# A change to a kernel

A Trainium2 kernel in Tile for eight cores. Each change is traced through the code before it is run; then its result is given, and at the end why.

## The inputs

From the reference program:

~~~python
D_MODEL = 1024
BATCH = 1
SEQ = 1024
DEPTH = 1
CHUNK = 64
D_MIX = D_MODEL
HEAD_DIM = 64
SGU_WIDTH = D_MIX // 4
SGU_HEADS = SGU_WIDTH // HEAD_DIM
SGU_BLOCK = 128
S5_WIDTH = D_MIX // 4
S5_GROUP = 16
S5_N_GROUPS = S5_WIDTH // S5_GROUP
S5_STATE = 64
S5_DT_MIN = 0.001
S5_DT_MAX = 0.1
ATTN_WIDTH = D_MIX // 2
ATTN_HEADS = ATTN_WIDTH // HEAD_DIM
BAND_CHUNKS = 9
BAND = BAND_CHUNKS * CHUNK
MAX_REL = 256
IN_COLS = 2 * SGU_WIDTH + S5_WIDTH + 3 * ATTN_WIDTH
OUT_NORM_GROUP = 64
N_EXPERT_GROUPS = 4
EXPERTS_PER_GROUP = 4
N_EXPERTS = N_EXPERT_GROUPS * EXPERTS_PER_GROUP
TOP_K = 2
D_EXPERT = D_MODEL // 4
EPS = 1e-6
NEG_INF = -1e30
kernel_name = "hybrid_chunk_causal_parallel_heads_hmoe"
~~~

The reference program's inputs, by name, type and shape, before any split over the cores:

~~~text
x: bfloat16 [1, 1024, 1024]
norm_mix: bfloat16 [1, 1024]
w_in: bfloat16 [1, 1024, 2304]
sgu_norm: bfloat16 [1, 256]
sgu_w: bfloat16 [1, 4, 128, 128]
sgu_b: bfloat16 [1, 4, 128]
s5_lambda_re: bfloat16 [1, 16, 64]
s5_lambda_im: bfloat16 [1, 16, 64]
s5_log_dt: bfloat16 [1, 16]
s5_b_re: bfloat16 [1, 16, 64, 16]
s5_b_im: bfloat16 [1, 16, 64, 16]
s5_c_re: bfloat16 [1, 16, 16, 64]
s5_c_im: bfloat16 [1, 16, 16, 64]
s5_d: bfloat16 [1, 256]
s5_glu_w: bfloat16 [1, 256, 256]
s5_glu_b: bfloat16 [1, 256]
q_norm: bfloat16 [1, 64]
k_norm: bfloat16 [1, 64]
rel_bias: bfloat16 [1, 8, 513]
out_norm: bfloat16 [1, 1024]
w_out: bfloat16 [1, 1024, 1024]
norm_ffn: bfloat16 [1, 1024]
router_group_w: bfloat16 [1, 1024, 4]
router_group_b: bfloat16 [1, 4]
router_expert_w: bfloat16 [1, 4, 1024, 4]
router_expert_b: bfloat16 [1, 4, 4]
w_gate: bfloat16 [1, 16, 1024, 256]
w_up: bfloat16 [1, 16, 1024, 256]
w_down: bfloat16 [1, 16, 256, 1024]
~~~

## The kernel

This version passes the check below. Parts that the changes do not touch are left out, as marked.

~~~python
import ml_dtypes
import numpy as np
import concourse.bass as bass
from concourse import mybir
from concourse.libnrt import CoreAddress, get_dma_mask_from_physical, logical_to_physical_core_id
G8 = [list(range(8))]
BF = mybir.dt.bfloat16
F16 = mybir.dt.float16
F32 = mybir.dt.float32
U32 = mybir.dt.uint32
A = mybir.AluOpType
ACT = mybir.ActivationFunctionType
X = mybir.AxisListType.X
EPS = 1e-6
CAP = 64
def input_shard_spec():
    c8 = ("core_a", "core_b", "hbm")
    s = {"rel_bias": (None, c8, None)}
    for k in ("s5_lambda_re", "s5_lambda_im"):
        s[k] = (None, c8, None)
    s["s5_log_dt"] = (None, c8)
    for k in ("s5_b_re", "s5_b_im", "s5_c_re", "s5_c_im"):
        s[k] = (None, c8, None, None)
    s["s5_d"] = (None, c8)
    return s
def _const_table():
    t = np.zeros((128, 1160), np.float32)
    i = np.arange(128)
    t[:, 0:128] = np.eye(128)
    t[:, 128:256] = np.eye(128)[::-1]
    t[:, 256:384] = (i[:, None] <= i[None, :])
    t[:, 384:644] = np.arange(260)[None, :]
    for e in range(4):
        t[e, 644 + 128 * e:644 + 128 * (e + 1)] = 1.0
    return t.astype(ml_dtypes.bfloat16)
def kernel(tc, ins, outs):
    nc = tc.nc
    out = outs[0]
    V, S, T, GP, SP = nc.vector, nc.scalar, nc.tensor, nc.gpsimd, nc.sync
    from contextlib import ExitStack
    with ExitStack() as es:
        E = mybir.EngineType
        es.enter_context(tc.manual_schedule(engines={E.SP, E.PE, E.DVE, E.Activation, E.Pool}))
        pool = es.enter_context(tc.tile_pool(name="sb", bufs=1))
        work = es.enter_context(tc.tile_pool(name="wk", bufs=2))
        psum = es.enter_context(tc.tile_pool(name="ps", bufs=1, space=bass.MemoryType.PSUM))
        def one(shape, dt, name="pone"):
            return psum.tile(shape, dt, name=name, tag="one", bufs=4)
        def big(shape, dt, name="pbig"):
            return psum.tile(shape, dt, name=name, tag="big", bufs=2)
        def sb(shape, dt, name, tag=None):
            return pool.tile(shape, dt, name=name, tag=tag or name)
        cst = sb([128, 1160], BF, "cst")
        ct = nc.inline_tensor(_const_table(), name="ctab")
        ident, J, UT, iota = cst[:, 0:128], cst[:, 128:256], cst[:, 256:384], cst[:, 384:640]
        iota1 = cst[:, 385:641]
        s5p = sb([128, 4], BF, "s5p")
        rows = sb([32, 128], BF, "rows")
        pid = SP.partition_id()
        xown = sb([128, 1024], BF, "xown")
        SP.dma_start(out=xown[:], in_=ins["x"][0, bass.ds(pid * 128, 128), :])
        S.dma_start(out=cst[:, 0:256], in_=ct[:, 0:256])
        S.dma_start(out=rows[0:8, :], in_=ins["norm_mix"][0].rearrange("(k p) -> k p", p=128))
        S.dma_start(out=rows[8:16, :], in_=ins["norm_ffn"][0].rearrange("(k p) -> k p", p=128))
        GP.dma_start(out=s5p[:, 0:1], in_=ins["s5_lambda_re"][0].rearrange("g p -> (g p)").unsqueeze(1))
        GP.dma_start(out=s5p[:, 1:2], in_=ins["s5_lambda_im"][0].rearrange("g p -> (g p)").unsqueeze(1))
        for g in range(2):
            GP.dma_start(out=s5p[64 * g:64 * g + 64, 2:3], in_=ins["s5_log_dt"][0, g:g + 1].partition_broadcast(64))
        crow = sb([128, 128], BF, "crow", "Pm")
        GP.dma_start(out=crow[:], in_=ct[:, 384:512])
        erow = sb([1, 1024], BF, "erow", "uv")
        GP.dma_start(out=erow[:, 0:384], in_=ins["rel_bias"][0, 0:1, 129:513])
        w_in = ins["w_in"]
        wraw = sb([128, 8, 224], BF, "wraw")
        for c0, n, base, step in ((0, 64, 768, 64), (64, 64, 1280, 64), (128, 64, 1792, 64), (192, 32, 512, 32)):
            SP.dma_start(out=wraw[:, :, c0:c0 + n],
                         in_=w_in[0, :, bass.ds(pid * step + base, n)].rearrange("(k p) c -> p k c", p=128))
        def bcast_row(eng, name, ap, n):
            t = sb([128, n], BF, name)
            eng.dma_start(out=t[:], in_=ap.partition_broadcast(128))
            return t
        s5b = sb([128, 2, 16], BF, "s5b")
        s5c = sb([128, 2, 16], BF, "s5c")
        for q, nm in enumerate(("re", "im")):
            GP.dma_start(out=s5b[:, q, :], in_=ins["s5_b_" + nm][0].rearrange("g p h -> (g p) h"))
        qg = bcast_row(GP, "qg", ins["q_norm"][0], 64)
        kg = bcast_row(GP, "kg", ins["k_norm"][0], 64)
        nhalf = sb([128, 16], F32, "nhalf")
        GP.memset(nhalf[:], -0.5)
        def rsqrt_(ap):
            n = ap.free_size()
            GP.tensor_tensor(out=ap, in0=ap, in1=nhalf[:, 0:n].rearrange("p (a b) -> p a b", a=ap.shape[1])
                             if len(ap.shape) == 3 else nhalf[:, 0:n], op=A.pow)
        junk = sb([128, 1024], BF, "junk")
        xsf = sb([128, 514], F32, "xs")
        xs = xsf[:].bitcast(BF)
        xgf = sb([128, 8, 514], F32, "xg")
        xg = xgf[:].bitcast(BF)
        xoT = xs[:, 0:1024].rearrange("p (k t) -> p k t", t=128)
        GP.memset(xsf[:, 513:514], 0.0)
        pt = one([128, 8, 128], BF, "pt")
        for k in range(8):
            T.transpose(pt[:, k, :], xown[:, 128 * k:128 * (k + 1)], ident)
        S.activation(out=junk[:], in_=xown[:], func=ACT.Square, accum_out=xsf[:, 512:513])
        V.tensor_copy(out=xoT[:], in_=pt[:])
        with tc.collective(replica_groups=G8, shared_outs=[xgf[:]], sems=1) as cc:
            inc = cc.remote_dma_broadcast_einops(xgf[:], xsf[:], remote_sem=cc.sems[0], repeat="R p f -> S p R f")
            cc.wait_inc(cc.sems[0], inc, acquire=[xgf[:]])
        gate_ = sb([1, 4], BF, "gate_")
        SP.dma_start(out=gate_[:], in_=xg[0:1, 7, 0:4])
        wsgu = sb([128, 8, 512], BF, "wsgu")
        for k in range(2):
            SP.dma_start(out=wsgu[:, 4 * k:4 * k + 4, :], in_=w_in[0, 512 * k:512 * k + 512, 0:512].rearrange("(k p) c -> p k c", p=128))
        edram = nc.dram_tensor("edram", [1, 1024], BF)
        H = sb([128, 640], BF, "H")
        eap = edram[:, :]
        V.tensor_copy(out=erow[:, 384:1024], in_=erow[:, 383:384].broadcast_to([1, 640]))
        GP.dma_start(out=edram[:, :], in_=erow[:])
        SP.dma_start(out=H[:], in_=bass.AP(eap.tensor, 0, [[1, 128], [1, 640]]))
        s5d = sb([32, 1], BF, "s5d")
        sguw = sb([128, 4, 128], BF, "sguw")
        sgub_r = sb([4, 128], BF, "sgub_r")
        sgun = sb([128, 256], BF, "sgun")
        onorm = sb([128, 512], BF, "onorm")
        ohead = sb([128, 64], BF, "ohead")
        wr = sb([128, 8, 20], BF, "wr")
        wown = sb([128, 1024], BF, "wown", "late2")
        glub = sb([1, 256], BF, "glub")
        gluw = sb([128, 2, 256], BF, "gluw")
        rb = sb([128, 20], BF, "rb")
        loads = []
        for q, nm_ in enumerate(("re", "im")):
            for g in range(2):
                loads.append((s5c[64 * g:64 * g + 64, q, :], ins["s5_c_" + nm_][0, g].rearrange("h p -> p h")))
        loads += [
            (s5d[:], ins["s5_d"][0].unsqueeze(1)),
            (sguw[:], ins["sgu_w"][0].rearrange("h i j -> i h j")),
            (sgub_r[:], ins["sgu_b"][0]),
            (sgun[:], ins["sgu_norm"][0].partition_broadcast(128)),
            (onorm[:], ins["out_norm"][0, 0:512].partition_broadcast(128)),
            (ohead[:], ins["out_norm"][0, bass.ds(pid * 64 + 512, 64)].partition_broadcast(128)),
            (wr[:, :, 0:4], ins["router_group_w"][0].rearrange("(k p) g -> p k g", p=128)),
        ]
        for g in range(4):
            loads.append((wr[:, :, 4 + 4 * g:8 + 4 * g], ins["router_expert_w"][0, g].rearrange("(k p) e -> p k e", p=128)))
        loads += [
            (wown[:], ins["w_out"][0, bass.ds(pid * 128, 128), :]),
            (glub[:], ins["s5_glu_b"][0:1, :]),
            (gluw[:], ins["s5_glu_w"][0].rearrange("(k p) c -> p k c", p=128)),
# ... lines 150 to 153 left out
        def ld(n):
            for _ in range(n):
                if loads:
                    dst, src = loads.pop(0)
                    SP.dma_start(out=dst, in_=src, allow_slow_non_contiguous=True)
        wout = sb([128, 8, 1024], BF, "wout")
        paced = []
        for k in range(4):
            paced.append((wout[:, 2 * k:2 * k + 2, :], ins["w_out"][0, 256 * k:256 * (k + 1), :].rearrange("(k p) c -> p k c", p=128)))
        wg, wu, wd = [], [], []
        def weight(nm_, e, base):
            return ins[nm_][0, bass.ds(base + e, 1)].rearrange("o (k p) f -> p (o k) f", p=128)
        own = nc.s_assert_within(pid >> 1, 0, 3, skip_runtime_bounds_check_because="the core index is in range(8)") * 4
        for e in range(4):
            a = sb([128, 8, 256], BF, f"wg{e}")
            b = sb([128, 8, 256], BF, f"wu{e}")
            c = sb([128, 2, 1024], BF, f"wd{e}")
            paced.append((a[:], weight("w_gate", e, own)))
            paced.append((b[:], weight("w_up", e, own)))
            wg.append(a)
            wu.append(b)
            wd.append(c)
        for e in range(4):
            paced.append((wd[e][:], weight("w_down", e, own)))
        def pace(eng, n=1):
            for _ in range(n):
                if paced:
                    dst, src = paced.pop(0)
                    eng.memset(dst[0:1, 0, 0:1], 0.0)
                    SP.dma_start(out=dst, in_=src)
        gT = sb([128, 16], F32, "gT")
        pg = one([128, 16], BF, "pg")
        T.transpose(pg[:], rows[0:16, :], ident[0:16, 0:16])
        V.tensor_copy(out=gT[:], in_=pg[:])
        xog = sb([128, 8, 128], F16, "xog", "late")
        PR = sb([128, 2, 9], F32, "PR")
        GP.memset(PR[:, 0, 0:1], 1.0)
        GP.memset(PR[:, 1, 0:1], 0.0)
        SE = sb([128, 2, 8, 2, 16], F32, "SE")
        OE = sb([128, 2, 9, 2, 16], F32, "OE")
        BE = sb([128, 2, 2, 16], F32, "BE")
        GP.memset(SE[:], 0.0)
        GP.memset(OE[:], 0.0)
        GP.memset(BE[:], 0.0)
        Hs = sb([128, 2, 129], F32, "Hs")
        GP.memset(Hs[:, :, 0:1], 0.0)
        TM = sb([128, 2, 4, 32], F32, "TM")
        GP.memset(TM[:], 0.0)
        Vt = sb([128, 8, 65], F16, "Vt")
        GP.memset(Vt[:, :, 64:65], 1.0)
        GP.tensor_tensor(out=xog[:], in0=xoT[:], in1=gT[:, 0:8].unsqueeze(2).broadcast_to([128, 8, 128]), op=A.mult)
        vown, rown = sb([128, 1], F32, "vown"), sb([128, 1], F32, "rown")
        rhalf = sb([128, 1], F32, "rhalf")
        GP.tensor_scalar(out=vown[:], in0=xsf[:, 512:513], scalar1=1.0 / 1024, scalar2=EPS, op0=A.mult, op1=A.add)
        GP.tensor_tensor(out=rown[:], in0=vown[:], in1=nhalf[:, 0:1], op=A.pow)
        GP.tensor_scalar(out=rhalf[:], in0=rown[:], scalar1=0.5, scalar2=None, op0=A.mult)
        vx = sb([128, 8], F32, "vx")
        rstd = sb([128, 8], F32, "rstd")
        GP.tensor_scalar(out=vx[:].unsqueeze(2), in0=xgf[:, :, 512:513], scalar1=1.0 / 1024, scalar2=EPS, op0=A.mult, op1=A.add)
        GP.tensor_tensor(out=rstd[:], in0=vx[:], in1=nhalf[:, 0:8], op=A.pow)
        pf = sb([128, 4], F32, "pf")
        V.tensor_copy(out=pf[:, 0:3], in_=s5p[:, 0:3])
        sc = sb([128, 24], F32, "sc")
        def c1(j):
            return sc[:, j:j + 1]
        RM = 12582912.0
        P1 = 6.28125
        P2 = float(2 * np.pi - 6.28125)
        LIM = 3.1415925
        S.activation(out=c1(0), in_=pf[:, 2:3], func=ACT.Exp)
        V.tensor_tensor(out=c1(1), in0=pf[:, 0:1], in1=c1(0), op=A.mult)
        whi = sb([128, 8, 224], F16, "whi")
        wlo = sb([128, 8, 128], BF, "wlo")
        for k in range(8):
            S.activation(out=whi[:, k, :], in_=wraw[:, k, :], func=ACT.Copy, scale=gT[:, k:k + 1])
        S.activation(out=c1(3), in_=c1(1), func=ACT.Exp)
        rdec = sb([128, 1], F32, "rdec")
        S.activation(out=rdec[:], in_=c1(1), func=ACT.Exp, scale=8.0)
        V.tensor_tensor(out=c1(4), in0=pf[:, 1:2], in1=c1(0), op=A.mult)
        V.tensor_copy(out=c1(16), in_=c1(4))
        V.tensor_scalar(out=c1(5), in0=c1(4), scalar1=float(np.pi / 2), scalar2=None, op0=A.add)
        V.tensor_scalar(out=sc[:, 13:15], in0=sc[:, 4:6], scalar1=float(1 / (2 * np.pi)), scalar2=RM, op0=A.mult, op1=A.add)
        V.tensor_scalar(out=sc[:, 13:15], in0=sc[:, 13:15], scalar1=-RM, scalar2=None, op0=A.add)
        V.scalar_tensor_tensor(out=sc[:, 4:6], in0=sc[:, 13:15], scalar=-P1, in1=sc[:, 4:6], op0=A.mult, op1=A.add)
        V.scalar_tensor_tensor(out=sc[:, 4:6], in0=sc[:, 13:15], scalar=-P2, in1=sc[:, 4:6], op0=A.mult, op1=A.add)
        V.tensor_scalar(out=sc[:, 4:6], in0=sc[:, 4:6], scalar1=-LIM, scalar2=LIM, op0=A.max, op1=A.min)
        S.activation(out=sc[:, 6:8], in_=sc[:, 4:6], func=ACT.Sin)
        for k in range(8):
            V.scalar_tensor_tensor(out=wlo[:, k, :], in0=wraw[:, k, 0:128], scalar=gT[:, k:k + 1],
                                   in1=whi[:, k, 0:128], op0=A.mult, op1=A.subtract)
        qkg = sb([128, 64], F32, "qkg")
        V.scalar_tensor_tensor(out=qkg[:], in0=qg[:], scalar=0.125, in1=kg[:], op0=A.mult, op1=A.mult)
        V.tensor_tensor(out=c1(9), in0=pf[:, 0:1], in1=pf[:, 0:1], op=A.mult)
        V.scalar_tensor_tensor(out=c1(9), in0=pf[:, 1:2], scalar=pf[:, 1:2], in1=c1(9), op0=A.mult, op1=A.add)
        V.reciprocal(out=c1(9), in_=c1(9))
        V.tensor_scalar(out=c1(10), in0=pf[:, 1:2], scalar1=-1.0, scalar2=None, op0=A.mult)
        id16 = sb([128, 128], F16, "id16")
        V.tensor_copy(out=id16[:], in_=ident)
        idf = sb([128, 128], F32, "idf")
        V.tensor_copy(out=idf[:], in_=ident)
        V.tensor_tensor(out=PR[:, 0, 1:2], in0=c1(7), in1=c1(3), op=A.mult)
        V.tensor_tensor(out=PR[:, 1, 1:2], in0=c1(6), in1=c1(3), op=A.mult)
        ctmp = sb([128, 2, 16], F32, "ctmp")
        def cmul(dre, dim, are, aim, bre, bim, n):
            t = ctmp[:, 0, 0:n]
            u = ctmp[:, 1, 0:n]
            V.tensor_scalar(out=t, in0=aim, scalar1=bim, scalar2=-1.0, op0=A.mult, op1=A.mult)
            V.tensor_scalar(out=u, in0=aim, scalar1=bre, scalar2=None, op0=A.mult)
            V.scalar_tensor_tensor(out=dre, in0=are, scalar=bre, in1=t, op0=A.mult, op1=A.add)
            V.scalar_tensor_tensor(out=dim, in0=are, scalar=bim, in1=u, op0=A.mult, op1=A.add)
        V.tensor_scalar(out=c1(8), in0=PR[:, 0, 1:2], scalar1=-1.0, scalar2=None, op0=A.add)
        cmul(c1(11), c1(12), c1(8), PR[:, 1, 1:2], pf[:, 0:1], c1(10), 1)
        V.tensor_scalar(out=sc[:, 11:13], in0=sc[:, 11:13], scalar1=c1(9), scalar2=None, op0=A.mult)
        Bb = sb([128, 2, 16], F32, "Bb")
# ... lines 268 to 272 left out
        t2 = sb([128, 9, 16], F32, "t2")
        def cexp(dst, pw, n, b, qs=(0, 1)):
            for q in qs:
                p0 = pw[:, q, :].unsqueeze(2).broadcast_to([128, n, 16])
                p1 = pw[:, 1 - q, :].unsqueeze(2).broadcast_to([128, n, 16])
                GP.tensor_tensor(out=t1[:, 0:n, :], in0=p0, in1=b[:, 0, :].unsqueeze(1).broadcast_to([128, n, 16]), op=A.mult)
                GP.tensor_tensor(out=t2[:, 0:n, :], in0=p1, in1=b[:, 1, :].unsqueeze(1).broadcast_to([128, n, 16]), op=A.mult)
                for g in range(2):
                    ps = slice(64 * g, 64 * g + 64)
                    GP.tensor_tensor(out=dst[ps, q, :, g, :], in0=t1[ps, 0:n, :], in1=t2[ps, 0:n, :],
                                     op=A.subtract if q == 0 else A.add)
        PRv = sb([128, 2, 8], F32, "PRv")
        for l in range(8):
            V.tensor_copy(out=PRv[:, :, 7 - l:8 - l], in_=PR[:, :, l:l + 1])
        def be():
            for g in range(2):
                ps = slice(64 * g, 64 * g + 64)
                GP.tensor_copy(out=BE[ps, 0, g, :], in_=Bb[ps, 0, :])
                GP.tensor_scalar(out=BE[ps, 1, g, :], in0=Bb[ps, 1, :], scalar1=-1.0, scalar2=None, op0=A.mult)
        qk = sb([128, 8, 384], F16, "qk")
        QKT = sb([128, 3, 1024], F16, "QKT")
        zs = sb([128, 8, 32], F32, "zs")
        Uc = sb([128, 8, 32], F32, "Uc")
        z_, rq_ = {}, {}
        def proj(b):
            z = one([128, 2, 224], F32, "z")
            for u in range(2):
                i = 2 * b + u
                for k in range(8):
                    lhsT = xg[:, i, 128 * k:128 * (k + 1)]
                    T.matmul(z[:, u, :], lhsT=lhsT, rhs=whi[:, k, :], start=(k == 0), stop=False)
                    T.matmul(z[:, u, 0:128], lhsT=lhsT, rhs=wlo[:, k, :], start=False, stop=(k == 7))
            z_[b] = z
        def projA(b):
            z = z_[b]
            sq = work.tile([128, 4, 64], F32, name="sq")
            S.activation(out=sq[:].rearrange("p (u h) d -> p u (h d)", u=2), in_=z[:, :, 0:128], func=ACT.Square)
            ss = work.tile([128, 4], F32, name="ss")
            V.tensor_reduce(out=ss[:], in_=sq[:], axis=X, op=A.add)
            ev = work.tile([128, 2], F32, name="ev")
            V.tensor_scalar(out=ev[:], in0=vx[:, 2 * b:2 * b + 2], scalar1=EPS, scalar2=None, op0=A.mult)
            rq = work.tile([128, 2, 2], F32, name="rq")
            V.scalar_tensor_tensor(out=rq[:], in0=ss[:].rearrange("p (u h) -> p u h", h=2), scalar=1.0 / 64,
                                   in1=ev[:].unsqueeze(2).broadcast_to([128, 2, 2]), op0=A.mult, op1=A.add)
            rsqrt_(rq[:])
            for u in range(2):
                i = 2 * b + u
                S.activation(out=zs[:, i, :], in_=z[:, u, 192:224], func=ACT.Copy, scale=rstd[:, i:i + 1])
                SP.dma_start(out=Uc[16 * i:16 * (i + 1), :, :], in_=zs[:, i, :])
                S.activation(out=Vt[:, i, 0:64], in_=z[:, u, 128:192], func=ACT.Copy, scale=rstd[:, i:i + 1])
            rq_[b] = rq
        def projB(b):
            rq = rq_[b]
            qn = work.tile([128, 2, 2, 64], F32, name="qn")
            V.tensor_tensor(out=qn[:], in0=z_[b][:, :, 0:128].rearrange("p u (h d) -> p u h d", d=64),
                            in1=rq[:].unsqueeze(3).broadcast_to([128, 2, 2, 64]), op=A.mult)
            V.tensor_tensor(out=qn[:, :, 0, :], in0=qn[:, :, 0, :], in1=qkg[:].unsqueeze(1).broadcast_to([128, 2, 64]), op=A.mult)
            dst = qk[:, 2 * b:2 * b + 2, :].rearrange("p u (a d) -> p u a d", d=64)
            V.tensor_copy(out=dst[:, :, 0, :], in_=qn[:, :, 0, :])
            V.tensor_copy(out=dst[:, :, 2:4, :], in_=qn[:, :, 1:2, :].broadcast_to([128, 2, 2, 64]))
            V.tensor_tensor(out=dst[:, :, 1, :], in0=qn[:, :, 0, :], in1=dst[:, :, 0, :], op=A.subtract)
            V.tensor_tensor(out=dst[:, :, 4:6, :], in0=qn[:, :, 1:2, :].broadcast_to([128, 2, 2, 64]),
                            in1=dst[:, :, 2:4, :], op=A.subtract)
        def projT(b):
            for u in range(2):
                i = 2 * b + u
                pq = one([128, 3, 128], F16, "pq")
                for a in range(3):
                    T.transpose(pq[:, a, :], qk[:, i, 128 * a:128 * (a + 1)], id16[:])
                S.copy(out=QKT[:, :, 128 * i:128 * (i + 1)], in_=pq[:])
        def oe():
            GP.tensor_scalar(out=OEn[:], in0=OE[:, 1, 1:9, :, :], scalar1=-1.0, scalar2=None, op0=A.mult)
        s5cf = sb([128, 2, 16], F32, "s5cf")
        OEn = sb([128, 8, 2, 16], F32, "OEn")
        CS = sb([128, 2, 128], F32, "CS")
        SN = sb([128, 2, 128], F32, "SN")
        def gen_phasors():
            V.tensor_scalar(out=c1(17), in0=c1(16), scalar1=float(8 / (2 * np.pi)), scalar2=None, op0=A.mult)
            V.tensor_scalar(out=c1(18), in0=c1(17), scalar1=RM, scalar2=None, op0=A.add)
            V.tensor_scalar(out=c1(18), in0=c1(18), scalar1=-RM, scalar2=None, op0=A.add)
            V.tensor_tensor(out=c1(17), in0=c1(17), in1=c1(18), op=A.subtract)
            tu = sb([128, 2, 128], F32, "tu", "Zb")
            tk = sb([128, 2, 128], F32, "tk", "zt")
            V.tensor_scalar(out=tu[:, 0, :], in0=crow[:], scalar1=c1(17), scalar2=0.25, op0=A.mult, op1=A.add)
            V.tensor_scalar(out=tu[:, 1, :], in0=crow[:], scalar1=c1(17), scalar2=None, op0=A.mult)
            V.tensor_scalar(out=tk[:], in0=tu[:], scalar1=RM, scalar2=None, op0=A.add)
            yield
            V.tensor_scalar(out=tk[:], in0=tk[:], scalar1=-RM, scalar2=None, op0=A.add)
            V.tensor_tensor(out=tu[:], in0=tu[:], in1=tk[:], op=A.subtract)
            S.activation(out=CS[:], in_=tu[:], func=ACT.Sin, scale=6.283185)
            V.tensor_copy(out=SN[:, 0, :], in_=CS[:, 1, :])
            V.tensor_scalar(out=SN[:, 1, :], in0=CS[:, 1, :], scalar1=-1.0, scalar2=None, op0=A.mult)
        ST = sb([128, 2, 2, 128], F32, "ST")
        KT = sb([32, 8, 32], F32, "KT")
        s5df = sb([32, 1], F32, "s5df")
        U = sb([128, 2, 128], F32, "U")
        done, sent = [], []
        def s5_st():
            for q in range(2):
                pst = one([128, 2, 128], F32, "pst")
                for hf in range(2):
                    T.transpose(pst[:, hf, :], SE[:, q, 4 * hf:4 * hf + 4, :, :].rearrange("p s g h -> p (s g h)"), idf[:])
                S.copy(out=ST[:, q, :, :], in_=pst[:])
        def gen_s5():
# ... lines 377 to 388 left out
            zb = sb([128, 2, 128], F32, "zb", "Zb")
            cos2 = CS[:, 0:1, :].broadcast_to([128, 2, 128])
            V.tensor_tensor(out=za[:], in0=px[:], in1=cos2, op=A.mult)
            V.tensor_tensor(out=zb[:, 0, :], in0=px[:, 1, :], in1=SN[:, 0, :], op=A.mult)
            V.tensor_tensor(out=zb[:, 1, :], in0=px[:, 0, :], in1=SN[:, 1, :], op=A.mult)
            V.tensor_tensor(out=za[:], in0=za[:], in1=zb[:], op=A.add)
            yield
            rb_ = rdec[:].broadcast_to([128, 128])
            for q in range(2):
                V.tensor_tensor_scan(out=zb[:, q, :], data0=rb_, data1=za[:, q, :], initial=0.0, op0=A.mult, op1=A.add)
# ... lines 399 to 417 left out
            pyf = py[:].rearrange("p a b -> p (a b)")
            S.activation(out=y2[:], in_=pyf, func=ACT.Square)
            S.activation(out=yr[:], in_=pyf, func=ACT.Copy, scale=0.5)
            yield
            V.tensor_scalar(out=y2[:], in0=y2[:], scalar1=0.044715, scalar2=1.0, op0=A.mult, op1=A.add)
            V.tensor_tensor(out=y2[:], in0=y2[:], in1=yr[:], op=A.mult)
            yield
            S.activation(out=y2[:], in_=y2[:], func=ACT.Tanh, scale=2 * 0.7978845608028654)
            yield
            V.scalar_tensor_tensor(out=yg[:].rearrange("p a b -> p (a b)"), in0=y2[:], scalar=1.0, in1=yr[:], op0=A.add, op1=A.mult)
# ... lines 428 to 432 left out
            S.copy(out=ysend[:], in_=pyt[:].rearrange("p a (b c) -> p (a b) c", c=32))
            with tc.collective(replica_groups=G8, shared_outs=[yrecv[:]], sems=1) as cc:
                inc = cc.remote_dma_broadcast_einops(yrecv[:], ysend[:], remote_sem=cc.sems[0],
                                                     rearrange="R (S c) t f -> S (c t) R f", sizes={"t": 8})
                cc.wait_inc(cc.sems[0], inc, acquire=[yrecv[:]])
            sent.append(1)
            yield 4.0
            yield from gen_glu()
        def gen_s5w():
            pk = one([32, 8, 32], F32, "pk")
            for q in range(2):
                T.matmul(pk[:].rearrange("p l c -> p (l c)"), lhsT=BE[:, q, :, :].rearrange("p g h -> p (g h)"),
                         rhs=OE[:, q, 0:8, :, :].rearrange("p l g h -> p (l g h)"), start=(q == 0), stop=(q == 1))
            yield
            S.copy(out=KT[:], in_=pk[:])
            yield
            V.scalar_tensor_tensor(out=KT[:, 0, :], in0=idf[0:32, 0:32], scalar=s5df[:], in1=KT[:, 0, :], op0=A.mult, op1=A.add)
            for s_ in range(4):
                ps = slice(32 * s_, 32 * s_ + 32)
                GP.tensor_copy(out=TM[ps, 0, s_:4, :], in_=KT[:, 0:4 - s_, :])
                GP.tensor_copy(out=TM[ps, 1, :, :], in_=KT[:, 4 - s_:8 - s_, :])
            yield 2.4
            done.append(1)
        def oe_(q):
            cexp(OE, PR, 9, s5cf, (q,))
# ... lines 458 to 461 left out
        yrecv = sb([128, 8, 32], F32, "yrecv")
        oall = sb([128, 1024], F16, "oall")
        def gen_norm(src, dst, gain, scale, nm):
            sq_ = sb([128, 4, 64], F32, nm + "sq", "gnsq")
            S.activation(out=sq_[:].rearrange("p g d -> p (g d)"), in_=src, func=ACT.Square)
# ... lines 467 to 483 left out
        def sgu_a():
            psg = one([128, 512], F32, "psg")
            for k in range(8):
                T.matmul(psg[:], lhsT=xog[:, k, :], rhs=wsgu[:, k, :], start=(k == 0), stop=(k == 7))
            psg_.append(psg)
        def gen_sgu_gelu():
            psg = psg_[0]
            S.activation(out=uv[:], in_=psg[:], func=ACT.Copy, scale=rhalf[:])
            tg = sb([128, 512], F32, "tg", "junk")
            S.activation(out=tg[:], in_=psg[:], func=ACT.Square, scale=rown[:])
            yield 1.0
            V.tensor_scalar(out=tg[:], in0=tg[:], scalar1=0.044715, scalar2=1.0, op0=A.mult, op1=A.add)
            V.tensor_tensor(out=tg[:], in0=tg[:], in1=uv[:], op=A.mult)
            yield 1.4
            S.activation(out=tg[:], in_=tg[:], func=ACT.Tanh, scale=2 * 0.7978845608028654)
            yield 1.2
            V.scalar_tensor_tensor(out=uv[:], in0=tg[:], scalar=1.0, in1=uv[:], op0=A.add, op1=A.mult)
            yield 1.2
            gsq = sb([128, 256], F32, "gsq", "gnsq")
            S.activation(out=gsq[:], in_=uv[:, 256:512], func=ACT.Square, accum_out=vst[:, 0:1])
            yield 0.8
            yield from gen_sgu()
        def gen_sgu():
            V.tensor_scalar(out=vst[:, 1:2], in0=vst[:, 0:1], scalar1=1.0 / 256, scalar2=EPS, op0=A.mult, op1=A.add)
            rsqrt_(vst[:, 1:2])
            pws = one([128, 4, 128], BF, "pws")
            for h in range(4):
                T.transpose(pws[:, h, :], sguw[:, h, :], ident)
            yield
            S.copy(out=wsT[:], in_=pws[:])
            GP.memset(wsT[64:128, :, 0:64], 0.0)
            pb = one([128, 4], BF, "pb")
            T.transpose(pb[:], sgub_r[:], ident[0:4, 0:4])
            yield
            V.tensor_copy(out=sgb[:], in_=pb[:])
# ... lines 519 to 529 left out
            yield from gen_ot(0)
        oT = sb([128, 8, 128], F16, "oT")
        def gen_ot(c):
            pot = one([128, 2, 128], F16, "pot")
            for k in range(2):
                T.transpose(pot[:, k, :], oall[:, 256 * c + 128 * k:256 * c + 128 * (k + 1)], id16[:])
            yield
            S.copy(out=oT[:, 2 * c:2 * c + 2, :], in_=pot[:])
# ... lines 538 to 540 left out
        Mg = sb([128, 8, 20], F32, "Mg")
        Mh = sb([128, 8, 20], F16, "Mh")
        Ml = sb([128, 8, 20], BF, "Ml")
        folded = []
        def gen_fold():
            wrf = sb([128, 8, 20], F32, "wrf")
            GP.tensor_tensor(out=wrf[:], in0=wr[:], in1=gT[:, 8:16].unsqueeze(2).broadcast_to([128, 8, 20]), op=A.mult)
            GP.tensor_copy(out=wrh[:], in_=wrf[:])
            GP.tensor_tensor(out=wrl[:], in0=wrf[:], in1=wrh[:], op=A.subtract)
            yield
            ptw = one([128, 8, 128], BF, "ptw")
            for k in range(8):
                T.transpose(ptw[:, k, :], wown[:, 128 * k:128 * (k + 1)], ident)
            yield
            wT = sb([128, 8, 128], BF, "wT", "xg")
            S.copy(out=wT[:, 0:4], in_=ptw[:, 0:4])
            yield
            S.copy(out=wT[:, 4:8], in_=ptw[:, 4:8])
            yield
            pm = one([128, 20], F32, "pm")
            for k in range(8):
                T.matmul(pm[:], lhsT=wT[:, k, :], rhs=wrh[:, k, :], start=(k == 0), stop=False)
                T.matmul(pm[:], lhsT=wT[:, k, :], rhs=wrl[:, k, :], start=False, stop=(k == 7))
            yield
            V.tensor_copy(out=Ms[:], in_=pm[:])
            with tc.collective(replica_groups=G8, shared_outs=[Mg[:]], sems=1) as cc:
                inc = cc.remote_dma_broadcast_einops(Mg[:], Ms[:], remote_sem=cc.sems[0], repeat="R p f -> S p R f")
                cc.wait_inc(cc.sems[0], inc, acquire=[Mg[:]])
            folded.append(1)
            yield 6.0
            V.tensor_copy(out=Mh[:], in_=Mg[:])
            V.tensor_tensor(out=Ml[:], in0=Mg[:], in1=Mh[:], op=A.subtract)
        osend = sb([128, 8, 64], F16, "osend")
        po_, pe_, PT_ = {}, {}, {}
        def att_s(i):
            j0 = max(0, i - 4)
            nb = i - j0 + 1
            nk = nb * 128
            ps = big([128, 1024], F32, "psS")
            for c0 in range(0, nk, 512):
                c1_ = min(nk, c0 + 512)
                ks = slice(j0 * 128 + c0, j0 * 128 + c1_)
                T.matmul(ps[:, c0:c1_], lhsT=QKT[:, 0, 128 * i:128 * (i + 1)], rhs=QKT[:, 1, ks], start=True, stop=False)
                T.matmul(ps[:, c0:c1_], lhsT=QKT[:, 0, 128 * i:128 * (i + 1)], rhs=QKT[:, 2, ks], start=False, stop=False)
                for c in range(c0, c1_, 128):
                    b = 4 - (nb - 1) + c // 128
                    T.matmul(ps[:, c:c + 128], lhsT=H[:, 512 - 128 * b:640 - 128 * b], rhs=J, start=False, stop=(c + 128 == c1_))
            nm = work.tile([128, 1], F32, name="nm")
            V.tensor_reduce(out=nm[:], in_=ps[:, 0:nk], axis=X, op=A.max, negate=True)
            pe = work.tile([128, 640], F16, name="pe")
            S.activation(out=pe[:, 0:nk], in_=ps[:, 0:nk], func=ACT.Exp, bias=nm[:])
            pe_[i] = pe
        def att_o(i):
            half, u = divmod(i, 4)
            j0 = max(0, i - 4)
            nb = i - j0 + 1
            ppt = one([128, 5, 128], F16, "ppt")
            for c in range(nb):
                T.transpose(ppt[:, c, :], pe_[i][:, 128 * c:128 * (c + 1)], id16[:])
            PT = work.tile([128, 5, 128], F16, name="PT")
            if i % 2:
                S.copy(out=PT[:, 0:nb, :], in_=ppt[:, 0:nb, :])
            else:
                V.tensor_copy(out=PT[:, 0:nb, :], in_=ppt[:, 0:nb, :])
            PT_[i] = PT
        def att_v(i):
            half, u = divmod(i, 4)
            j0 = max(0, i - 4)
            nb = i - j0 + 1
            PT = PT_[i]
            if u == 0:
                po_[half] = one([128, 4, 65], F32, "po")
            for c in range(nb):
                T.matmul(po_[half][:, u, :], lhsT=PT[:, c, :], rhs=Vt[:, j0 + c, :], start=(c == 0), stop=(c == nb - 1))
        oss = sb([128, 2, 8], F32, "oss")
        of = sb([128, 4, 65], F32, "of")
        osq = sb([128, 4, 64], F32, "osq")
        el = sb([128, 4], F32, "el")
        def at_src(i, n):
            return of[:] if i == 0 else po_[i // 4][:, i % 4:i % 4 + n, :]
        def at_a(i, n):
            po = at_src(i, n)
            ss, ee = oss[:, 0, i:i + n], oss[:, 1, i:i + n]
            if n == 1:
                S.activation(out=osq[:, 3, :], in_=po[:, 0, 0:64], func=ACT.Square, accum_out=ss)
            else:
                S.activation(out=osq[:, 0:n, :], in_=po[:, :, 0:64], func=ACT.Square)
                V.tensor_reduce(out=ss, in_=osq[:, 0:n, :], axis=X, op=A.add)
            V.tensor_copy(out=el[:, 0:n], in_=po[:, :, 64])
            V.scalar_tensor_tensor(out=ee, in0=el[:, 0:n], scalar=EPS, in1=el[:, 0:n], op0=A.mult, op1=A.mult)
        def at_b(i, n):
            ss, ee = oss[:, 0, i:i + n], oss[:, 1, i:i + n]
            V.scalar_tensor_tensor(out=ss, in0=ss, scalar=1.0 / 64, in1=ee, op0=A.mult, op1=A.add)
            rsqrt_(ss)
        def at_c(i, n):
            po = at_src(i, n)
            for u in range(n):
                V.scalar_tensor_tensor(out=osend[:, i + u, :], in0=po[:, u, 0:64], scalar=oss[:, 0, i + u:i + u + 1],
                                       in1=ohead[:], op0=A.mult, op1=A.mult)
        yflat = yrecv[:].rearrange("p r c -> p (r c)")
        def gen_glu():
            pgt = one([128, 2, 128], F32, "pgt")
            for k in range(2):
                T.transpose(pgt[:, k, :], yflat[:, 128 * k:128 * (k + 1)], idf[:])
            yield
            yT = sb([128, 2, 128], F16, "yT")
            V.tensor_copy(out=yT[:], in_=pgt[:])
            yield
            pgl = one([128, 256], F32, "pgl")
            for k in range(2):
                T.matmul(pgl[:], lhsT=yT[:, k, :], rhs=gluw[:, k, :], start=(k == 0), stop=False)
            T.matmul(pgl[:], lhsT=UT[0:1, :], rhs=glub[:], start=False, stop=True)
            yield
            th = sb([128, 256], F32, "th")
            S.activation(out=th[:], in_=pgl[:], func=ACT.Tanh, scale=0.5)
            yield
            ob = sb([128, 256], F32, "ob")
            V.scalar_tensor_tensor(out=ob[:], in0=th[:], scalar=1.0, in1=yflat, op0=A.add, op1=A.mult)
            yield from gen_norm(ob[:], oall[:, 256:512], onorm[:, 256:512], 0.5, "ob")
            yield
            yield from gen_ot(1)
        def keep_warm(dst, n):
            for _ in range(n):
                T.matmul(dst[:], lhsT=ident, rhs=xown[:, 0:512], start=True, stop=True)
        warm = big([128, 512], F32, "warm")
        keep_warm(warm, 16)
        ph_ = gen_phasors()
        s5, s5w, fold, sg_ = gen_s5(), gen_s5w(), gen_fold(), gen_sgu_gelu()
        lg = sb([128, 24], F32, "lg")
        g8 = sb([128, 8], F32, "g8")
        ld(4)
        proj(0)
        proj(1)
        be()
        projA(0)
        cexp(SE, PRv, 8, Bb, (0,))
        next(ph_)
        pace(GP)
        proj(2)
        for _ in ph_:
            pass
        S.activation(out=sc[0:1, 23:24], in_=nhalf[0:1, 0:1], func=ACT.Exp)
        pace(GP)
        projB(0)
        cexp(SE, PRv, 8, Bb, (1,))
        projA(1)
        GP.tensor_copy(out=s5cf[:], in_=s5c[:])
        oe_(0)
        proj(3)
        projA(2)
        projT(0)
# ... lines 692 to 702 left out
        GP.tensor_copy(out=s5df[:], in_=s5d[:])
# ... lines 704 to 756 left out
        V.tensor_copy(out=of[:], in_=po_[0][:])
# ... lines 758 to 787 left out
        at_c(7, 1)
        x2p = [big([128, 512], F32, "x2p0"), big([128, 512], F32, "x2p1")]
        def own_part(ks, first=False):
            for n in range(2):
                cs = slice(512 * n, 512 * (n + 1))
                if first:
                    T.matmul(x2p[n][:], lhsT=ident, rhs=xown[:, cs], start=True, stop=False)
                for k in ks:
                    T.matmul(x2p[n][:], lhsT=oT[:, k, :], rhs=wout[:, k, cs], start=False, stop=False)
        orecv = sb([128, 8, 64], F16, "orecv")
        with tc.collective(replica_groups=G8, shared_outs=[orecv[:]], sems=1) as cc:
            at_c(4, 3)
            inc = cc.remote_dma_broadcast_einops(orecv[:], osend[:], remote_sem=cc.sems[0], rearrange="R p S f -> S p R f")
            next(sg_, None)
            next(glu)
            plg = one([128, 20], F32, "plg")
            for k in range(8):
                T.matmul(plg[:], lhsT=xoT[:, k, :], rhs=wrh[:, k, :], start=(k == 0), stop=False)
                T.matmul(plg[:], lhsT=xoT[:, k, :], rhs=wrl[:, k, :], start=False, stop=False)
            own_part((), True)
            warm2 = one([128, 512], F32, "warm2")
            keep_warm(warm2, 5)
            own_part((0, 1))
            keep_warm(warm2, 3)
            for _ in glu:
                pass
            for _ in fold:
                pass
            cc.wait_inc(cc.sems[0], inc, acquire=[orecv[:]])
        pace(GP, 20)
        tab = sb([128, 4, 64], F16, "tab", "gnsq")
        offs = sb([128, 4], BF, "offs")
        for g in range(4):
            GP.tensor_scalar(out=tab[:, g, :], in0=iota1[:, 64 * g:64 * (g + 1)], scalar1=64.0 * g, scalar2=None, op0=A.add)
        GP.tensor_scalar(out=offs[:], in0=iota[:, 0:4], scalar1=128.0, scalar2=None, op0=A.mult)
# ... lines 823 to 826 left out
        V.tensor_copy(out=oT[:, 4:8, :], in_=pot2[:])
# ... lines 828 to 845 left out
        V.tensor_scalar(out=ss2[:, 2:3], in0=ss2[:, 0:1], scalar1=EPS, scalar2=None, op0=A.add)
        V.tensor_tensor(out=ss2[:, 3:4], in0=ss2[:, 1:2], in1=ss2[:, 2:3], op=A.add)
# ... lines 848 to 853 left out
        V.scalar_tensor_tensor(out=lg[:, 0:4], in0=plg[:, 0:4], scalar=r2, in1=rb[:, 0:4], op0=A.mult, op1=A.add)
# ... lines 855 to 857 left out
        V.max(out=mx[:, 0, :], in_=lg[:, 0:8])
        V.max_index(out=ix[:, 0, :], in_max=mx[:, 0, :], in_values=lg[:, 0:8])
        V.scalar_tensor_tensor(out=lg[:, 8:24], in0=plg[:, 4:20], scalar=r2, in1=rb[:, 4:20], op0=A.mult, op1=A.add)
        V.tensor_copy(out=ixf[:, 0, :], in_=ix[:, 0, :])
        oh = sb([128, 4], BF, "oh")
        V.tensor_scalar(out=oh[:], in0=iota[:, 0:4], scalar1=ixf[:, 0, 0:1], scalar2=None, op0=A.is_equal)
# ... lines 864 to 867 left out
        V.scalar_tensor_tensor(out=sl[:], in0=pc[:], scalar=1.0, in1=oh[:], op0=A.mult, op1=A.mult, accum_out=rank[:])
        Pm = sb([128, 256], BF, "Pm")
        V.tensor_scalar(out=Pm[:], in0=tab[:].rearrange("p g c -> p (g c)"), scalar1=rank[:], scalar2=None, op0=A.is_equal)
# ... lines 871 to 876 left out
        def hk(A_, B_, k):
            return A_[:, :, k, :] if k < 4 else B_[:, :, k - 4, :]
        gt = sb([128, 2, 4], F32, "gt")
        gates = sb([128, 4], BF, "gates")
        et = sb([128, 4, 4], F32, "et")
        def gate_up(e, pgu, w, ks):
            nb_ = len(pgu[w])
            for f in range(2):
                p_ = pgu[w][f * (nb_ - 1)][:, f * (2 - nb_), :]
                for k in ks:
                    T.matmul(p_.rearrange("p (a r c) -> p a r c", a=2, c=16), lhsT=(wg, wu)[w][e][:, k, 128 * f:128 * (f + 1)],
                             rhs=hk(hrA, hrB, k).rearrange("p r (a c) -> p a r c", a=2), start=(k == 0), stop=(k == 7))
        keep_warm(warm3, 2)
        with tc.collective(replica_groups=G8, shared_outs=[hrA[:], hrB[:], hrG], sems=3) as cc:
# ... lines 891 to 916 left out
            V.tensor_tensor(out=gates[:], in0=gt[:, 0, :], in1=gt[:, 1, :], op=A.add)
            cc.wait_inc(cc.sems[0], inc, acquire=[hrA[:]])
            cc.wait_inc(cc.sems[1], inc2, acquire=[hrB[:]])
            pgu0 = [[one([128, 1, 256], F32, "pgu") for _ in range(2)] for _ in range(2)]
            for w in range(2):
# ... lines 922 to 926 left out
            for w in range(2):
                gate_up(0, pgu0, w, range(4, 8))
            cc.wait_inc(cc.sems[2], inc3, acquire=[hrG])
        for n in range(2):
            S.copy(out=x2[:, 512 * n:512 * (n + 1)], in_=x2p[n][:])
        def unpermute():
            ppp = one([128, 2, 128], BF, "ppp")
            Pv = Pm[:].rearrange("p (s a c) -> p a s c", a=2, c=16)
            Pr = sb([128, 2, 8, 16], BF, "Pr")
            V.tensor_copy(out=Pr[:], in_=Pv)
            for a in range(2):
                T.transpose(ppp[:, a, :], Pr[:, a].rearrange("p s c -> p (s c)"), ident)
            V.tensor_copy(out=PTm[:], in_=ppp[:])
        PTm = sb([128, 2, 128], BF, "PTm")
        gbc = sb([128, 4, 256], BF, "gbc")
        HT = sb([128, 4, 2, 256], BF, "HT", "qk")
        for e in range(4):
# ... lines 944 to 973 left out
            sg = work.tile([128, 2, 256], BF, name="sg")
# ... lines 975 to 987 left out
        def overflow():
            most = nc.values_load(cni[:, 1, 0:1], engines=(E.SP, E.PE, E.DVE, E.Activation), min_val=0, max_val=128)
            with tc.If(most > CAP):
# ... lines 991 to 1010 left out
                for e in range(4):
# ... lines 1012 to 1023 left out
                    sg = work.tile([128, 2, 256], BF, name="sg")
# ... lines 1025 to 1043 left out
        NQ = 4
        W = 1024 // NQ
        def ev(q):
            return ev_[q // 2][:].rearrange("p (j r) f -> p j (r f)", j=2)[:, q % 2].rearrange("p (r f) -> p r f", f=W)
        def down(q, cc):
# ... lines 1049 to 1059 left out
            inc = cc.remote_dma_broadcast_einops(yb[q], ys[q], remote_sem=cc.sems[q],
                                                 rearrange="R (S s) a d -> S (R s) a d", sizes={"s": 16})
            cc.wait_inc(cc.sems[q], inc, acquire=[yb[q]])
        def finish(q, cc):
            pfin = big([128, W], F32, "pfin")
# ... lines 1065 to 1068 left out
            for arm in tc.SwitchCoreId([E.Pool, E.SP]):
# ... lines 1070 to 1077 left out
                else:
                    if q == 0:
                        cc.wait_entry_barrier(synchronizes=[rest[i] for i in range(NQ)])
                    cc.wait_inc(sem, sum(m.bit_count() for m in masks[1:]), acquire=[rest[q]])
                    SP.dma_start(out=out[0, :, W * q:W * (q + 1)].rearrange("(r p) f -> p r f", p=128), in_=e_)
        rest = [ev(q)[:, 1:8, :] for q in range(NQ)]
        with tc.collective(replica_groups=G8, shared_outs=yb + rest, sems=2 * NQ, alternate_barrier_sems=True) as cc:
# ... lines 1085 to 1094 left out
~~~

## The check

Each version is built for the chip and then run in the instruction-level simulator with its race detector on. The run must end, and the outputs must be finite and agree with the reference within bounds. A version can fail by a data race, a semaphore race, a deadlock, NaN or inf, wrong values, a read of memory that it has not written, or a refusal by the build. The simulator fills memory that was never written with NaN and refuses most reads of bytes that still belong to an earlier tile. Tile gives a tile its slot at its first write; tiles of one tag take their slots in the order in which the code first writes them, while other ready work may be reordered; a deadlock over slots is found when the kernel is built.

## Change 1, to the kernel above

~~~diff
--- before.py
+++ after.py
@@ -94,29 +94,34 @@
         junk = sb([128, 1024], BF, "junk")
         xsf = sb([128, 514], F32, "xs")
         xs = xsf[:].bitcast(BF)
-        xgf = sb([128, 8, 514], F32, "xg")
-        xg = xgf[:].bitcast(BF)
+        xgA = sb([128, 8, 256], F32, "xgA", "xg")
+        xgB = sb([128, 8, 258], F32, "xgB")
+        xgh = (xgA[:].bitcast(BF), xgB[:].bitcast(BF))
         xoT = xs[:, 0:1024].rearrange("p (k t) -> p k t", t=128)
         GP.memset(xsf[:, 513:514], 0.0)
-        pt = one([128, 8, 128], BF, "pt")
-        for k in range(8):
-            T.transpose(pt[:, k, :], xown[:, 128 * k:128 * (k + 1)], ident)
         S.activation(out=junk[:], in_=xown[:], func=ACT.Square, accum_out=xsf[:, 512:513])
-        V.tensor_copy(out=xoT[:], in_=pt[:])
-        with tc.collective(replica_groups=G8, shared_outs=[xgf[:]], sems=1) as cc:
-            inc = cc.remote_dma_broadcast_einops(xgf[:], xsf[:], remote_sem=cc.sems[0], repeat="R p f -> S p R f")
-            cc.wait_inc(cc.sems[0], inc, acquire=[xgf[:]])
+        with tc.collective(replica_groups=G8, shared_outs=[xgA[:], xgB[:]], sems=2) as cc:
+            incs = []
+            for h, (g_, c0, c1_) in enumerate(((xgA, 0, 256), (xgB, 256, 514))):
+                pt = one([128, 4, 128], BF, "pt")
+                for k in range(4):
+                    T.transpose(pt[:, k, :], xown[:, 512 * h + 128 * k:512 * h + 128 * (k + 1)], ident)
+                V.tensor_copy(out=xoT[:, 4 * h:4 * h + 4, :], in_=pt[:])
+                incs.append(cc.remote_dma_broadcast_einops(g_[:], xsf[:, c0:c1_], remote_sem=cc.sems[h], repeat="R p f -> S p R f"))
+            cc.wait_inc(cc.sems[0], incs[0], acquire=[xgA[:]])
+            cc.wait_inc(cc.sems[1], incs[1], acquire=[xgB[:]])
+        gT = sb([128, 16], F32, "gT")
+        pg = one([128, 16], BF, "pg")
+        T.transpose(pg[:], rows[0:16, :], ident[0:16, 0:16])
+        V.tensor_copy(out=gT[:], in_=pg[:])
         gate_ = sb([1, 4], BF, "gate_")
-        SP.dma_start(out=gate_[:], in_=xg[0:1, 7, 0:4])
+        SP.dma_start(out=gate_[:], in_=xgh[1][0:1, 7, 0:4])
         wsgu = sb([128, 8, 512], BF, "wsgu")
         for k in range(2):
             SP.dma_start(out=wsgu[:, 4 * k:4 * k + 4, :], in_=w_in[0, 512 * k:512 * k + 512, 0:512].rearrange("(k p) c -> p k c", p=128))
         edram = nc.dram_tensor("edram", [1, 1024], BF)
         H = sb([128, 640], BF, "H")
         eap = edram[:, :]
-        V.tensor_copy(out=erow[:, 384:1024], in_=erow[:, 383:384].broadcast_to([1, 640]))
-        GP.dma_start(out=edram[:, :], in_=erow[:])
-        SP.dma_start(out=H[:], in_=bass.AP(eap.tensor, 0, [[1, 128], [1, 640]]))
         s5d = sb([32, 1], BF, "s5d")
         sguw = sb([128, 4, 128], BF, "sguw")
         sgub_r = sb([4, 128], BF, "sgub_r")
@@ -181,10 +186,6 @@
                     dst, src = paced.pop(0)
                     eng.memset(dst[0:1, 0, 0:1], 0.0)
                     SP.dma_start(out=dst, in_=src)
-        gT = sb([128, 16], F32, "gT")
-        pg = one([128, 16], BF, "pg")
-        T.transpose(pg[:], rows[0:16, :], ident[0:16, 0:16])
-        V.tensor_copy(out=gT[:], in_=pg[:])
         xog = sb([128, 8, 128], F16, "xog", "late")
         PR = sb([128, 2, 9], F32, "PR")
         GP.memset(PR[:, 0, 0:1], 1.0)
@@ -204,13 +205,23 @@
         GP.tensor_tensor(out=xog[:], in0=xoT[:], in1=gT[:, 0:8].unsqueeze(2).broadcast_to([128, 8, 128]), op=A.mult)
         vown, rown = sb([128, 1], F32, "vown"), sb([128, 1], F32, "rown")
         rhalf = sb([128, 1], F32, "rhalf")
+        GP.dma_start(out=edram[:, :], in_=erow[:])
+        SP.dma_start(out=H[:], in_=bass.AP(eap.tensor, 0, [[1, 128], [1, 640]]))
         GP.tensor_scalar(out=vown[:], in0=xsf[:, 512:513], scalar1=1.0 / 1024, scalar2=EPS, op0=A.mult, op1=A.add)
         GP.tensor_tensor(out=rown[:], in0=vown[:], in1=nhalf[:, 0:1], op=A.pow)
         GP.tensor_scalar(out=rhalf[:], in0=rown[:], scalar1=0.5, scalar2=None, op0=A.mult)
         vx = sb([128, 8], F32, "vx")
         rstd = sb([128, 8], F32, "rstd")
-        GP.tensor_scalar(out=vx[:].unsqueeze(2), in0=xgf[:, :, 512:513], scalar1=1.0 / 1024, scalar2=EPS, op0=A.mult, op1=A.add)
+        GP.tensor_scalar(out=vx[:].unsqueeze(2), in0=xgB[:, :, 256:257], scalar1=1.0 / 1024, scalar2=EPS, op0=A.mult, op1=A.add)
         GP.tensor_tensor(out=rstd[:], in0=vx[:], in1=nhalf[:, 0:8], op=A.pow)
+        whi = sb([128, 8, 224], F16, "whi")
+        wlo = sb([128, 8, 128], BF, "wlo")
+        for k in range(8):
+            S.activation(out=whi[:, k, :], in_=wraw[:, k, :], func=ACT.Copy, scale=gT[:, k:k + 1])
+        for k in range(8):
+            V.scalar_tensor_tensor(out=wlo[:, k, :], in0=wraw[:, k, 0:128], scalar=gT[:, k:k + 1],
+                                   in1=whi[:, k, 0:128], op0=A.mult, op1=A.subtract)
+        V.tensor_copy(out=erow[:, 384:1024], in_=erow[:, 383:384].broadcast_to([1, 640]))
         pf = sb([128, 4], F32, "pf")
         V.tensor_copy(out=pf[:, 0:3], in_=s5p[:, 0:3])
         sc = sb([128, 24], F32, "sc")
@@ -222,10 +233,6 @@
         LIM = 3.1415925
         S.activation(out=c1(0), in_=pf[:, 2:3], func=ACT.Exp)
         V.tensor_tensor(out=c1(1), in0=pf[:, 0:1], in1=c1(0), op=A.mult)
-        whi = sb([128, 8, 224], F16, "whi")
-        wlo = sb([128, 8, 128], BF, "wlo")
-        for k in range(8):
-            S.activation(out=whi[:, k, :], in_=wraw[:, k, :], func=ACT.Copy, scale=gT[:, k:k + 1])
         S.activation(out=c1(3), in_=c1(1), func=ACT.Exp)
         rdec = sb([128, 1], F32, "rdec")
         S.activation(out=rdec[:], in_=c1(1), func=ACT.Exp, scale=8.0)
@@ -238,9 +245,6 @@
         V.scalar_tensor_tensor(out=sc[:, 4:6], in0=sc[:, 13:15], scalar=-P2, in1=sc[:, 4:6], op0=A.mult, op1=A.add)
         V.tensor_scalar(out=sc[:, 4:6], in0=sc[:, 4:6], scalar1=-LIM, scalar2=LIM, op0=A.max, op1=A.min)
         S.activation(out=sc[:, 6:8], in_=sc[:, 4:6], func=ACT.Sin)
-        for k in range(8):
-            V.scalar_tensor_tensor(out=wlo[:, k, :], in0=wraw[:, k, 0:128], scalar=gT[:, k:k + 1],
-                                   in1=whi[:, k, 0:128], op0=A.mult, op1=A.subtract)
         qkg = sb([128, 64], F32, "qkg")
         V.scalar_tensor_tensor(out=qkg[:], in0=qg[:], scalar=0.125, in1=kg[:], op0=A.mult, op1=A.mult)
         V.tensor_tensor(out=c1(9), in0=pf[:, 0:1], in1=pf[:, 0:1], op=A.mult)
@@ -294,15 +298,21 @@
         zs = sb([128, 8, 32], F32, "zs")
         Uc = sb([128, 8, 32], F32, "Uc")
         z_, rq_ = {}, {}
-        def proj(b):
-            z = one([128, 2, 224], F32, "z")
+        def proj(b, half=None):
+            if b < 2:
+                if half == 0:
+                    z_[b] = big([128, 2, 512], F32, "z")[:, :, 0:224]
+                ks = range(4) if half == 0 else range(4, 8)
+            else:
+                z_[b] = one([128, 2, 224], F32, "z")
+                ks = range(8)
+            z = z_[b]
             for u in range(2):
                 i = 2 * b + u
-                for k in range(8):
-                    lhsT = xg[:, i, 128 * k:128 * (k + 1)]
+                for k in ks:
+                    lhsT = xgh[k // 4][:, i, 128 * (k % 4):128 * (k % 4 + 1)]
                     T.matmul(z[:, u, :], lhsT=lhsT, rhs=whi[:, k, :], start=(k == 0), stop=False)
                     T.matmul(z[:, u, 0:128], lhsT=lhsT, rhs=wlo[:, k, :], start=False, stop=(k == 7))
-            z_[b] = z
         def projA(b):
             z = z_[b]
             sq = work.tile([128, 4, 64], F32, name="sq")
@@ -662,8 +672,10 @@
         def keep_warm(dst, n):
             for _ in range(n):
                 T.matmul(dst[:], lhsT=ident, rhs=xown[:, 0:512], start=True, stop=True)
-        warm = big([128, 512], F32, "warm")
-        keep_warm(warm, 16)
+        warm = one([128, 512], F32, "warm")
+        keep_warm(warm, 13)
+        proj(0, 0)
+        proj(1, 0)
         ph_ = gen_phasors()
         s5, s5w, fold, sg_ = gen_s5(), gen_s5w(), gen_fold(), gen_sgu_gelu()
         lg = sb([128, 24], F32, "lg")
~~~

### Trace

1. The diff, hunk by hunk.
 - a) `xgf` [128,8,514] becomes `xgA` [128,8,256] (tag "xg") and `xgB` [128,8,258]. `pt` becomes two [128,4,128] tiles of tag "one". The collective has two sems and two broadcasts.
 - b) `gT` and `pg` move up, and the `gate_` load reads `xgh[1]`.
 - c) The erow fill, the `edram` store and the `H` load leave their place.
 - d) The old `gT`/`pg` block goes.
 - e) The `edram` store and `H` load reappear after `rhalf` is allocated. `vx` reads `xgB`. `whi` and `wlo` move up, and the erow fill follows them.
 - f) The old `whi` and `wlo` loops go.
 - g) `proj(b, half)` puts z for b<2 in tag "big", in two k halves.
 - h) `warm` moves to tag "one" with 13 matmuls, followed by `proj(0, 0)` and `proj(1, 0)`.

2. Exchange shapes. Half h=0 sends `xsf[:, 0:256]`, which is bf16 columns 0 to 511, or xoT blocks k=0..3. These are the bytes that `xoT[:, 0:4, :]` has just received. Half h=1 sends f32 columns 256:514: blocks k=4..7 in 256:512, the Square sum in 512 and the memset zero in 513. The Square activation and the memset both come earlier in the code. The source widths 256 and 258 equal the destination widths. Does the second copy into `xoT` touch bytes the first broadcast is still reading? It writes f32 columns 256:512, which are disjoint from 0:256. The range arithmetic settles it.

3. Semaphores of the exchange. Broadcast h increments `cc.sems[h]`, and `cc.wait_inc(cc.sems[0], incs[0], acquire=[xgA[:]])` and its sibling each wait on their own semaphore for their own count. With `sems=2`, indices 0 and 1 exist. The skill page on DMA warns about two in-flight transfers sharing one semaphore; here each transfer has its own.

4. Readers of the gathered tiles. The statistic was at column 512 of 514 and is now at 512-256=256 of `xgB`; `xgB[:, :, 256:257]` takes it. The matmul operand `xgh[k // 4][:, i, 128 * (k % 4):...]` gives, for k=0, `xgA` bf16 0:128; for k=3, 384:512 (xgA holds 512); for k=4, `xgB` 0:128; for k=7, 384:512 (xgB holds 516). `wT`, tag "xg", needs 8·128·2=2048 bytes in a slot of 8192, and its first write comes after the proj reads. The two tiles together take 8192+8256=16448 bytes, the same as 8·514·4 before.

5. PSUM space. `big([128, 2, 512], F32)` is 4096 bytes, two banks, the same as `psS` [128,1024] F32. Two "big" slots use four banks and four "one" slots the other four, eight in all. Slots of "one" in write order: pt, pt, pg, warm, then z(2) into the first pt's slot, which the copy to `xoT` has already read. z(0) and z(1) take both "big" slots, and the later `psS` tiles must follow their readers `projA` and `projB`; both `projA(0)` and `projA(1)` appear printed before later work, while `projB(1)` and the first `att_s` lie partly in lines left out.

6. Accumulation in proj. With half 0, b=0: u=0 runs k=0..3 into `z[:, 0, :]` in the first bank, `start` at k=0; u=1 runs k=0..3 into the second bank, since the u stride is 512 fp32, a whole bank. Does the second `start` clear the bits of u=0's open group? The skill page on PSUM says `first_mm` clears the whole 2 KiB bank it writes and only that bank. The groups sit in different banks, so the sums survive until `proj(0)` with `half=None` continues at k=4..7, stopping at k=7. That call takes the `else` range because `half == 0` is false, and reuses `z_[b]`. A shared-bank layout would have lost u=0; the 512 padding prevents it. For b=2 and 3, each u group is complete before the next starts.

7. Moved weights. `whi` reads `wraw` (SP loads, earlier) and `gT` (copied from `pg` earlier); `wlo` reads `whi`, written by the loop just above it. `proj(0, 0)` comes later than both. `rows` and `ident` are loaded before `pg`. Each read follows its writer in code order.

8. The erow chain. Writers of `erow`: `GP.dma_start(out=erow[:, 0:384], in_=ins["rel_bias"]...)` covers elements 0 to 383, and `V.tensor_copy(out=erow[:, 384:1024], in_=erow[:, 383:384]...)` covers 384 to 1023. Before the change, the fill preceded `GP.dma_start(out=edram[:, :], in_=erow[:])`. Now the store stands after `rhalf` and the fill stands after the `wlo` loop, some lines later. Does the store still see the fill? Tile builds dependencies from the order in which accesses are written: a read followed by a later write is a write-after-read, so the fill waits for the store, not the reverse. `erow[:]` reads all 1024 elements, of which 640 have no writer yet.

9. Could any other tile have written those bytes? `erow` has tag "uv" and is that tag's first writer in the printed code; `uv` itself comes much later in `gen_sgu_gelu`. No printed line writes 384:1024 earlier. The bytes are thus memory never written, filled with NaN.

10. What the store feeds. `H` is read as `[[1, 128], [1, 640]]`, so H[p,c]=e[p+c], up to 127+639=766. In `att_s`, i=0 uses only b=4, `H[:, 0:128]`, indices to 254; i=1 reaches b=3, indices to 382; i=2 reaches b=2, `H[:, 256:384]`, indices 256 to 510, past 383. So bands at i≥2 use the unfilled elements, and NaN would go on into scores, softmax and outputs. The tail is not idle padding.

11. Remaining place: the `H` load still follows the `edram` store in code order, so it is ordered on it; the fault is only in what the store reads. The `keep_warm` count of 13 changes only timing.

12. Weighing. The split exchange, the split proj and the moved weights each close. The store of `erow[:]` ahead of the fill of columns 384:1024 is certain on every schedule, because the recorded dependency puts the fill after the store. The first failure expected is at that DMA: a read of 640 elements never written. NaN in attention rows would be the consequence downstream, so E is the near alternative, but the unwritten read comes first.

Verdict before the run: it reads memory that it has not written, or goes out of bounds (chance of passing: 3 in 100).

### Result

The version read memory that it had not written, or went out of bounds.

~~~text
concourse.bass_interp.WorkerFailure: Worker process crashed during simulation: 1 (exit code 1), 2 (exit code 1), 5 (exit code 1), 6 (exit code 1), 8 (exit code 1)
Worker 1 raised RuntimeError: Attempt to read data for sbuf tensor erow_121 (id: 11) accessed memory that's partially uninitialized
(The other workers' errors are in this exception's `raised`, and on stderr.)
~~~

## Trying a fix

Step 8 found this fault. The message names `erow`, whose elements 384 to 1023 have no writer when the moved `edram` store reads all 1024. The store and the `H` load must follow the fill; placing them there keeps the change's late fill.

~~~diff
--- before.py
+++ after.py
@@ -206,6 +206,4 @@
         vown, rown = sb([128, 1], F32, "vown"), sb([128, 1], F32, "rown")
         rhalf = sb([128, 1], F32, "rhalf")
-        GP.dma_start(out=edram[:, :], in_=erow[:])
-        SP.dma_start(out=H[:], in_=bass.AP(eap.tensor, 0, [[1, 128], [1, 640]]))
         GP.tensor_scalar(out=vown[:], in0=xsf[:, 512:513], scalar1=1.0 / 1024, scalar2=EPS, op0=A.mult, op1=A.add)
         GP.tensor_tensor(out=rown[:], in0=vown[:], in1=nhalf[:, 0:1], op=A.pow)
@@ -223,4 +221,6 @@
                                    in1=whi[:, k, 0:128], op0=A.mult, op1=A.subtract)
         V.tensor_copy(out=erow[:, 384:1024], in_=erow[:, 383:384].broadcast_to([1, 640]))
+        GP.dma_start(out=edram[:, :], in_=erow[:])
+        SP.dma_start(out=H[:], in_=bass.AP(eap.tensor, 0, [[1, 128], [1, 640]]))
         pf = sb([128, 4], F32, "pf")
         V.tensor_copy(out=pf[:, 0:3], in_=s5p[:, 0:3])
~~~

The load, fill, store and `H` load then stand in dependency order, so all 1024 elements are written before the store. Pool now waits for the Vector fill behind `whi` and `wlo`, whose inputs come from earlier loads and `gT`, so no cycle arises. No tile is added. The main risk is a fault hidden so far, such as the two "big" slots of `z` when `att_s` follows in left-out lines. Chance of passing: 88 in 100.

The patched version passed the check.

The passing run confirms the order load, fill, store, `H` load; the patched version was not run on a chip. The patch cures the fault, and the wait of the store on the fill is one that the data needs. It gives up the store's early place on Pool: later Pool work now stands behind a store that waits for `whi` and `wlo`. Moving the fill up before the store would also mend it, at the cost of the change's late fill.

## Why change 1 failed

The rule that decides the case is that a consumer gets its edge only from writers above it in code order; it comes from the code and from the way Tile records dependencies. In the passing kernel the fill stood directly before the store.

A chip would be harmed, though this was not run: the store would send whatever the unfilled bytes held, and `att_s` from i=2 on uses elements past 383 of `edram` through `H`.

The trace in hindsight. The forecast was right. Step 8 decided it, by seeing that the fill, now written after the store, is ordered behind it; step 9 excluded any other printed writer. Steps 8 and 10 hold on a recount: 1024-384=640 elements without a writer, and 127+383=510 as the last index of the i=2 slice `H[:, 256:384]`.

Step 5 left the lifetime of z(1) partly to left-out lines, `projB(1)` among them. The patched version keeps the split exchange and the z tiles in "big" unchanged and passes, so that doubt and those of steps 2, 3, 4 and 6 are settled for the simulator. NaN downstream, named as the near alternative, was not reached: the run stopped at the read.

To carry over. When a change moves a producer and its consumer in separate pieces, compare their new positions in code order, and check that every byte of a whole-tile read such as `erow[:]` already has a writer above it.
